# A change to a kernel

A Trainium2 kernel in raw Bass. Each change is traced through the code before it is run; then its result is given, and at the end why.

## The inputs

From the reference program:

~~~python
D_MODEL = 1024
BATCH = 1
SEQ = 512
DEPTH = 1
MEM_LEN = 256
RMS_EPS = 1e-6
SB_HEADS = 16
SB_HEAD_DIM = 64
SB_WIDTH = SB_HEADS * SB_HEAD_DIM
SB_BLOCK = 128
SSM_EXPAND = 2
SSM_INNER = SSM_EXPAND * D_MODEL
SSM_HEAD_DIM = 64
SSM_HEADS = SSM_INNER // SSM_HEAD_DIM
SSM_GROUPS = 4
SSM_STATE = 128
SSM_CONV = 4
SSM_CHUNK = 128
SSM_CONV_DIM = SSM_INNER + 2 * SSM_GROUPS * SSM_STATE
XA_HEADS = 4
XA_HEAD_DIM = D_MODEL // XA_HEADS
FFN_HIDDEN = ((8 * D_MODEL + 767) // 768) * 256
IN_SIZES = (SB_WIDTH, SB_WIDTH, SB_WIDTH, SSM_INNER, SSM_CONV_DIM, SSM_HEADS, D_MODEL, D_MODEL)
IN_WIDTH = 3 * SB_WIDTH + SSM_INNER + SSM_CONV_DIM + SSM_HEADS + 2 * D_MODEL
D_MIX = D_MODEL
ATT_HEADS = 8
ATT_KV_HEADS = 2
ATT_HEAD_DIM = 64
WINDOW = 128
ATT_BLOCK = 128
GLA_HEADS = 4
GLA_DK = 64
GLA_DV = 128
GLA_GATE_RANK = 16
GLA_TAU = 16.0
GLA_CHUNK = 64
PEER_HEADS = 8
PEER_QDIM = 256
N_KEYS = 128
N_EXPERTS = N_KEYS * N_KEYS
PEER_TOPK = 16
PEER_BLOCK = 128
NORM_EPS = 1e-6
def setup_inputs(seed=0):
    out = dict(first_inputs(seed))
    for name, value in second_inputs(seed + 1).items():
        if name != "x":
            out[name + "_2"] = value
    return out
def setup_inputs(seed=0):
    import zlib
    import numpy as np
    out = dict(_drawn_inputs(seed))
    spreads = {}
    factors = {'conv_b': 6.051,
     'g_ssm_norm': 4.271,
     'g_post_mix': 3.417,
     'g_pre_xa': 4.412,
     'g_mem': 2.973,
     'g_post_xa': 4.338,
     'g_pre_ffn': 4.05,
     'g_post_ffn': 5.765,
     'b_ada_2': 7.166,
     'norm1_w_2': 8.0,
     'attn_sinks_2': 35.856,
     'gla_gate_up_2': 2.737,
     'gla_gate_bias_2': 8.0,
     'gla_norm_w_2': 8.0,
     'norm2_w_2': 8.0,
     'peer_wq_2': 7.557,
     'peer_subkeys_2': 7.551,
     'peer_u_2': 8.0,
     'peer_v_2': 7.494,
     'final_norm_w_2': 7.352}
    for name, (base, spread) in spreads.items():
        noise = np.random.default_rng([zlib.crc32(name.encode()), seed]).standard_normal(out[name].shape)
        drawn = base * np.exp(spread * noise) if base else spread * noise
        out[name] = __import__('jax').numpy.asarray(drawn.astype(out[name].dtype))
    for name, factor in factors.items():
        out[name] = (out[name] * factor).astype(out[name].dtype)
    return out
~~~

## The kernel

This version passes the check below. Parts that the changes do not touch are left out, as marked.

~~~python
import numpy as np
import concourse.bass as bass
from concourse import mybir
F32 = mybir.dt.float32
F32R = mybir.dt.float32r
U32 = mybir.dt.uint32
ACT = mybir.ActivationFunctionType
ALU = mybir.AluOpType
AX = mybir.AxisListType.X
P = 128
D = 1024
T = 512
NT = T // P
KD = D // P
MEM = 256
EPS = 1e-6
KB = 1024
WK, WSLOTS = 2, 4
# ... lines 19 to 22 left out
KF = FFN // P
# ... lines 24 to 50 left out
C_IDENT, C_NEGGE, C_NEGONE, C_LE, C_GT, C_ONE = (P * i for i in range(6))
# ... lines 52 to 54 left out
C_END = C_IOTA + P
# ... lines 56 to 66 left out
V_PRE, V_MEM, V_XA, V_FFN, V_N1, V_N2, V_C = (KD * i for i in range(7))
V_SSM = 7 * KD
V_CB = V_SSM + 16
V_CW = V_CB + 24
V_BADA = V_CW + 96
V_GLAN = V_BADA + 48
V_END = V_GLAN + 1
R_DTB, R_ALOG, R_DSK, R_SINK = 0, 32, 64, 96
R_END = 104
def weight_stream(a):
    groups, chunks = [], []
    def group(name, w, segments, ktiles=KD, jobs=4, evac="av"):
        view = w.rearrange("(k p) n -> p k n", p=P)
        first = len(chunks)
        for k0 in range(0, ktiles, WK):
            kn = min(WK, ktiles - k0)
            chunks.append((len(groups), k0, kn, [(view[:, k0:k0 + kn, c0:c1], dst, c1 - c0) for c0, c1, dst in segments]))
        groups.append((name, first, len(chunks) - 1, jobs, evac))
# ... lines 85 to 92 stand in the diff
    plain("v", w_in, OFF_V, 2)
    plain("br", a["w_br_att"], 0, 2)
    plain("ga", w_in, OFF_GA, 2, evac="a")
    plain("xbc", w_in, OFF_XBC, 6, evac="a")
    group("dt", w_in, [(OFF_DT, OFF_DT + P, 0)], jobs=1, evac="a")
    plain("z", w_in, OFF_Z, 4, evac="a")
    plain("gs", w_in, OFF_GS, 2, evac="a")
    plain("bs", a["w_br_ssm"], 0, 2, 16, evac="v")
    plain("mix", a["w_mix_out"], 0, 2)
    plain("xk", a["w_xkv"], 0, 2)
    plain("xv", a["w_xkv"], 1024, 2)
    plain("xq", a["w_xq"], 0, 2)
# ... lines 105 to 112 stand in the diff
    group("in2", w_in2, [(OFF2_GK, OFF2_GK + 256, 0), (OFF2_AK + 64, OFF2_AK + 128, 256), (OFF2_AK, OFF2_AK + 64, 320),
                         (OFF2_GLR, OFF2_GLR + 16, 384)])
    group("in3", w_in2, [(OFF2_GV, OFF2_GV + 512, 0)])
    group("in4", w_in2, [(OFF2_GG, OFF2_GG + 512, 0)])
    plain("out", a["w_out_2"], 0, 2)
    plain("pq", a["peer_wq_2"], 0, 4, evac="a")
    return groups, chunks
def build_program(nc, a, out):
    from contextlib import ExitStack
    GROUPS, CHUNKS = weight_stream(a)
    G = {name: g for g, (name, *_) in enumerate(GROUPS)}
    acc_before = [sum(x[3] for x in GROUPS[:g]) for g in range(len(GROUPS) + 1)]
    act_evacs = [sum("a" in x[4] for x in GROUPS[:g]) for g in range(len(GROUPS) + 1)]
# ... lines 126 to 132 stand in the diff
        CONST = 16512
        WRAW = CONST + 10 * KB + 512
        WHI = WRAW + 16 * KB
        WLO = WHI + 16 * KB
        XRES = WLO + 16 * KB
        HA = XRES + 16 * KB
        HB = HA + 16 * KB
        M = HB + 16 * KB
        A = M + 16 * KB
        TT = A + 48 * KB
        def at(name, base, off_kb, shape, dt=F32):
            return nc.alloc_sbuf_tensor_at(name, shape, dt, offset=base + int(off_kb * KB))
        cst = at("cst", CONST, 0, [P, C_END])
        vec = at("vec", CONST, 8, [P, V_END])
# ... lines 147 to 150 left out
        ident = cst[:, C_IDENT:C_IDENT + P]
# ... lines 152 to 163 left out
        wraw = at("wraw", WRAW, 0, [P, WSLOTS, WK, 512])
        whi = at("whi", WHI, 0, [P, WSLOTS, WK, 512], F32R)
        wlo = at("wlo", WLO, 0, [P, WSLOTS, WK, 512], F32R)
# ... lines 167 to 169 left out
        u_out = at("u_out", HA, 0, [P, NT, D])
# ... lines 171 to 217 left out
        px = at("px", TT, 16, [P, 2, 4, MEM])
        ptx = at("ptx", TT, 0, [P, 8, T])
        guhi = at("guhi", M, 0, [P, KF, T], F32R)
        gulo = at("gulo", M, 44, [P, KF, T], F32R)
# ... lines 222 to 231 stand in the diff
        aq_t = at("aq_t", A, 0, [P, 4, T])
        ak_t = at("ak_t", A, 8, [P, T])
        ak_x = at("ak_x", A, 10, [P, T])
        av_t = at("av_t", A, 12, [P, T])
# ... lines 236 to 315 left out
        ps = ctx.enter_context(nc.psum_tensor("ps", [P, 8, 512], F32))
        def b4(bank, n=4):
            return ps[:, bank, :].rearrange("p (n c) -> p n c", n=n)
        consts_landed = sem("consts_landed")
        x_landed = sem("x_landed")
        landed = [sem(f"w_landed{j}") for j in range(WSLOTS)]
        w_hi = sem("w_hi")
        w_lo = sem("w_lo")
# ... lines 324 to 326 left out
        dve_evac = sem("dve_evac")
# ... lines 328 to 356 left out
        def s(name):
            if name not in S:
                S[name] = sem(name)
            return S[name]
# ... lines 361 to 369 left out
        def used(eng, n):
            if n in last_of_group:
                eng.wait_ge(acc_ready, acc_before[last_of_group[n] + 1])
            else:
                eng.wait_ge(w_used, open_chunks_before[n + 1])
        def acc_wait(eng, g, j):
            eng.wait_ge(acc_ready, acc_before[g] + j + 1)
        block = ctx.enter_context(nc.Block())
        NCHUNK = len(CHUNKS)
        def sync_program(sp):
            sp.dma_start(x_res[:], a["x"][0].rearrange("(i p) d -> p i d", p=P)).then_inc(x_landed, 16)
            sp.dma_start(cst[:], a["cst"]).then_inc(consts_landed, 16)
            sp.dma_start(vec[:], a["vec"]).then_inc(consts_landed, 16)
            sp.dma_start(row[:, 0:R_END], a["row"].broadcast_to((P, R_END))).then_inc(consts_landed, 16)
# ... lines 384 to 396 stand in the diff
                        sp.wait_ge(s("u_mm"), n + 1)
                    else:
                        sp.wait_ge(s("v_mm"), n - NKEYS + 1)
# ... lines 400 to 403 left out
                sp.dma_start(stream[m % STREAM][:].rearrange("p a b -> p (a b)"), tile).then_inc(landed[m % STREAM], 16)
                if m == NKEYS + 64:
                    sp.wait_ge(x_spilled, 32)
                    sp.dma_start(xf[:], x_kept).then_inc(x_landed, 16)
                    sp.dma_start(gate2f[:], gate2_kept).then_inc(x_landed, 16)
                    sp.dma_start(gfin[:], a["g_final"].broadcast_to((P, D))).then_inc(x_landed, 16)
            for i in range(NT):
                sp.wait_ge(s("out_ready"), i + 1)
                sp.dma_start(out[0].rearrange("(i p) d -> p i d", p=P)[:, i, :], yout[:, i, :]).then_inc(s("out_stored"), 16)
            sp.wait_ge(s("out_stored"), 16 * NT)
        def scalar_program(act):
            steps = [0]
            rounded = [0]
            def link(ins):
                steps[0] += 1
                ins.then_inc(act_step, 1)
                act.wait_ge(act_step, steps[0])
            def round_upto(n_last):
# ... lines 422 to 434 stand in the diff
                ins.then_inc(act_evac, 1)
            def to_features(dst, base_tile, scale=1.0, n=T):
                return lambda j, bank: act.activation(dst[:, base_tile + j, :], ps[:, bank, 0:n], ACT.Copy, scale=scale)
            def to_tokens(dst, half):
                return lambda j, bank: act.activation(dst[:, j, 512 * half:512 * half + 512], ps[:, bank, :], ACT.Copy)
# ... lines 440 to 454 left out
            def rms_round(r, gain):
                for k in range(KD):
                    act.wait_ge(tr_ready, KD * r + k + 1)
                    act.activation(hhi[:, k, :], ps[:, k, :], ACT.Copy, scale=vec[:, gain + k:gain + k + 1]).then_inc(h_hi, 1)
# ... lines 459 to 492 left out
            def round_heads(hp):
                act.wait_ge(o_ready, 2 * hp + 2)
                act.activation(ohi[:, hp, :], ps[:, 6 + hp % 2, :], ACT.Copy).then_inc(o_hi, 1)
# ... lines 496 to 507 left out
            def silu_tiles(f):
                dst = [xst, xst, xst, xst, b_t, c_t][f]
                for j in range(4):
# ... lines 511 to 513 left out
                    act.activation(dst[:, j, :], cacc[:, j, :], ACT.Silu, bias=vec[:, V_CB + 4 * f + j:V_CB + 4 * f + j + 1]).then_inc(s("xs_ready"), 1)
            def x_tokens(f):
                for j in range(2):
                    act.wait_ge(s("xtr_ready"), 4 * f + j + 1)
                    act.activation(xs[:, :, P * (4 * f + j):P * (4 * f + j + 1)], b4(4 * (G[f"xbc{f}"] % 2) + j), ACT.Copy).then_inc(s("xtok_ready"), 1)
            for f in range(6):
                if f == 0:
                    act.wait_ge(s("merged_done"), 8)
                def copy_raw(j, bank):
                    if f >= 1:
                        act.wait_ge(s("conv_ready"), 4 * f)
                    return act.activation(raw[:, j, 3:515], ps[:, bank, :], ACT.Copy)
                if 1 <= f <= 4:
                    round_upto(GROUPS[G[f"xbc{f}"]][2] + WSLOTS - 2)
# ... lines 528 to 533 stand in the diff
            act.wait_ge(s("dt_dve"), 1)
            link(act.activation(dtb[:], dta[:], ACT.Abs))
            link(act.activation(dtb[:], dtb[:], ACT.Exp, scale=-1.0))
            act.activation(dtb[:], dtb[:], ACT.Ln, bias=1.0).then_inc(s("dt_act"), 1)
            act.wait_ge(s("acs_ready"), 1)
            act.activation(eacs[:], b4(5)[:, :, 0:32], ACT.Exp)
            act.activation(ecd[:], b4(5)[:, :, 32:64], ACT.Exp)
            act.activation(dta[:], b4(5)[:, :, 32:64], ACT.Copy).then_inc(s("dt_act"), 1)
            act.wait_ge(s("dt_dve"), 3)
            act.activation(dtb[:], dtb[:], ACT.Exp).then_inc(s("dt_act"), 1)
            for u in range(16):
# ... lines 545 to 547 left out
                act.activation(btok[:, u % 2, :], ps[:, 4, P:2 * P], ACT.Copy).then_inc(s("btok_ready"), 1)
                act.wait_ge(s("seg_ready"), u + 1)
                act.activation(dec[:, u % 2, 0:4, :], b4(2 * (u % 2)), ACT.Exp)
                act.activation(dec[:, u % 2, 4:8, :], b4(2 * (u % 2) + 1), ACT.Exp).then_inc(s("dec_ready"), 1)
# ... lines 552 to 558 left out
            def gates_s(i):
                group(G[f"gs{i}"], range(4), lambda j, bank: act.activation(gate_s[:, 4 * i + j, :], ps[:, bank, :], ACT.Sigmoid))
# ... lines 561 to 563 left out
            for n in range(0, 16, 2):
                i, g = n % 4, n // 4
                ysl = xs[:, i, 512 * g:512 * g + 512]
                act.activation(ysl, ysl, ACT.Copy, scale=rstdy[:, n:n + 1]).then_inc(s("ysc_ready"), 1)
            gates_s(1)
# ... lines 569 to 575 stand in the diff
                    acc_wait(act, G["bs1"], 3)
                act.activation(ohi[:, k, :], merged[:, k, :], ACT.Copy).then_inc(o_hi, 1)
            act.dma_start(mem_s[:], a["mem"][0].rearrange("(i p) d -> p i d", p=P)).then_inc(s("vectors_landed"), 16)
            act.wait_ge(s("vectors_landed"), 16)
# ... lines 580 to 587 left out
            for k in range(KD):
                act.wait_ge(s("mtr_ready"), k + 1)
                act.activation(mhi[:, k, :], ps[:, k, 0:MEM], ACT.Copy, scale=vec[:, V_MEM + k:V_MEM + k + 1]).then_inc(s("m_hi"), 1)
            act.wait_ge(dve_evac, dve_evacs[G["mix1"] + 1])
# ... lines 592 to 601 left out
            for i in range(NT):
# ... lines 603 to 609 left out
                act.activation(ptx[:, 0:4, P * i:P * i + P], b4(4 + 2 * (i % 2)), ACT.Copy).then_inc(s("pt_act"), 1)
            for d in range(0, KD):
                act.wait_ge(s("ox_ready"), d + 1)
                act.activation(ohi[:, d, :], ps[:, d, :], ACT.Copy).then_inc(o_hi, 1)
            act.dma_start(grow[:], a["g_post_xa"].broadcast_to((P, D))).then_inc(grow_landed, 16)
            for i in range(2):
                group(G[f"xo{i}"], (0, 1), to_tokens(u_out, i))
            act.wait_ge(dve_evac, dve_evacs[G["xo1"] + 1])
            act.wait_ge(act_evac, act_evacs[G["xo1"] + 1])
# ... lines 619 to 626 stand in the diff
                    act.activation(guhi[:, 2 * f + j, :], gtmp[:, f % 2, j, :], ACT.Copy).then_inc(s("gu_hi"), 1)
            for f in range(11):
                def gate_up(j, bank):
                    if f >= 2:
# ... lines 631 to 644 stand in the diff
            sublayer_squares(2, u_out)
            rms_squares(3)
            for k in range(KD):
                act.wait_ge(s("aff_ready"), k + 1)
                act.activation(hhi[:, k, :], haff[:, k, :], ACT.Copy).then_inc(h_hi, 1)
            group(G["in0"], (0, 1), to_features(aq_t, 0, 0.125))
            group(G["in1"], (0, 1), lambda j, bank: act.activation([ak_t, av_t][j][:, :], ps[:, bank, :], ACT.Copy))
            group(G["in2"], (0, 1), to_features(gk_t, 0))
            group(G["in3"], (0, 1), to_tokens(gv_s, 0))
            group(G["in4"], (0, 1), to_tokens(gg_s, 0))
            for n in range(4):
                act.wait_ge(s("gates_mm"), n + 1)
                act.activation((gate1, gate2)[n // 2][:, 512 * (n % 2):512 * (n % 2) + 512], ps[:, 4 + n, :], ACT.Copy).then_inc(s("gates_done"), 1)
# ... lines 658 to 668 left out
            for b in range(NT):
                if b + 1 < NT:
                    sw_exp(b + 1)
                for n in range(4):
                    if n % 2 == 0:
# ... lines 674 to 677 left out
                        act.activation(sw_pt[:, 4 * n:4 * n + 4, :][:, m, :], b4(4 + n)[:, m, :], ACT.Copy).then_inc(s("sw_pta"), 1)
                act.wait_ge(s("sw_o"), b + 1)
                act.activation(hhi[:, 0:4, P * b:P * b + P], b4(4), ACT.Copy).then_inc(s("sw_ohi"), 1)
# ... lines 681 to 698 left out
            for c in range(NT):
                act.wait_ge(s("ktr_ready"), c + 1)
                act.activation(k_tok[:, c, :], ps[:, 4 + c, 0:256], ACT.Copy).then_inc(s("ktok_ready"), 1)
            act.activation(gg_s[:], gg_s[:], ACT.Silu).then_inc(s("sgg_ready"), 1)
            root(mpg[:])
            for f in range(4):
                act.wait_ge(s("gotr_ready"), f + 1)
                act.activation(hhi[:, 4 + f, :], ps[:, f, :], ACT.Copy, scale=vec[:, V_GLAN:V_GLAN + 1]).then_inc(s("go_hi"), 1)
# ... lines 707 to 709 left out
            for k in range(KD):
                act.wait_ge(s("aff_ready"), KD + k + 1)
                act.activation(hhi[:, k, :].rearrange("p (a t) -> p a t", a=2), haff2[:, :, k, :], ACT.Copy).then_inc(h_hi, 1)
# ... lines 713 to 717 left out
            for i in range(4):
                group(G[f"pq{i}"], range(4), query_tiles(i))
                if i == 0:
                    for n in range(2):
# ... lines 722 to 724 left out
                        act.activation(h2_s[:, n, 512:1024], ps[:, 4 * (1 - G["pq0"] % 2) + 2 * n + 1, :], ACT.Copy).then_inc(s("h2_ready"), 1)
# ... lines 726 to 729 left out
                act.activation(sc0[:, 2 * i:2 * i + 2, :, :].rearrange("p a b c -> p (a b c)"), ps[:, b0, :], ACT.Copy).then_inc(s("sc_ready"), 1)
# ... lines 731 to 754 left out
            act.activation(slot_t[:].rearrange("p a t -> p (a t)"), ps[:, 2:4, :].rearrange("p a b -> p (a b)")[:, 0:3 * ND], ACT.Copy).then_inc(s("slots_ready"), 1)
# ... lines 756 to 772 left out
            for i, t in enumerate((0, 2, 3, 1)):
# ... lines 774 to 777 left out
        def gpsimd_program(pool):
            rests = [0]
            def rest_upto(n_last):
# ... lines 781 to 792 stand in the diff
            def mask_logs(h):
                pool.wait_ge(sp_ready, h + 1)
                for view, n in ((sb_p[:, h % 2, :].rearrange("p (n c) -> p n c", c=256)[:, 0::2, 0:P], 3), (sb_p[:, h % 2, 896:1024], 1)):
                    pattern = [[0, n], [1, P]] if n > 1 else [[1, P]]
                    pool.affine_select(out=view, in_=view, compare_op=ALU.is_gt, fill=0.0, base=0, pattern=pattern,
                                       channel_multiplier=-1).then_inc(sp_masked, 1)
            def mask_weights(h):
                pool.wait_ge(w_ready, h + 1)
                for view, n in ((sb_w[:, h % 2, :].rearrange("p (n c) -> p n c", c=256)[:, 0::2, 0:P], 3), (sb_w[:, h % 2, 896:1024], 1)):
                    pattern = [[0, n], [1, P]] if n > 1 else [[1, P]]
                    pool.affine_select(out=view, in_=view, compare_op=ALU.is_gt, fill=0.0, base=0, pattern=pattern,
# ... lines 804 to 813 left out
            for u in range(16):
# ... lines 815 to 817 left out
                pool.tensor_tensor(segl[:, u % 2], gt.unsqueeze(1).to_broadcast([P, 8, P]),
                                   adt[:, c, 8 * g:8 * g + 8].unsqueeze(2).to_broadcast([P, 8, P]), ALU.mult).then_inc(s("segl_ready"), 1)
# ... lines 820 to 822 left out
                pool.tensor_tensor(xd[:, u % 2], xg, dtt[:, c, 8 * g:8 * g + 8].unsqueeze(2).to_broadcast([P, 8, SSM_P]), ALU.mult)
                pool.tensor_tensor(xe[:, u % 2], xg, dtw[:, c, 8 * g:8 * g + 8].unsqueeze(2).to_broadcast([P, 8, SSM_P]), ALU.mult).then_inc(s("xde_ready"), 1)
                pool.wait_ge(s("xde_ready"), u + 1)
                pool.tensor_tensor(xg, xg, row[:, R_DSK + 8 * g:R_DSK + 8 * g + 8].unsqueeze(2).to_broadcast([P, 8, SSM_P]), ALU.mult).then_inc(s("dx_ready"), 1)
            after("gs0")
# ... lines 828 to 830 left out
                ysl = xs[:, i, 512 * g:512 * g + 512]
                pool.tensor_scalar(ysl, ysl, rstdy[:, n:n + 1], None, ALU.mult).then_inc(s("ysc_ready"), 1)
            after("bs1")
# ... lines 834 to 840 stand in the diff
            pool.tensor_tensor(q_in[:], gl_q[:], gq_t[:], ALU.mult).then_inc(s("qin_ready"), 1)
            pool.wait_ge(s("gla_act"), 3)
            pool.tensor_tensor(k_out[:], gl_k[:], gk_t[:], ALU.mult).then_inc(s("kout_ready"), 1)
# ... lines 844 to 850 left out
            after("out1")
# ... lines 852 to 892 left out
        def tensor_program(pe):
            def transpose(dst, src):
                return pe.transpose(dst, src, ident)
            def evacuated(name):
# ... lines 897 to 915 stand in the diff
                            pe.matmul(dst, lh, rh, start=k == 0, stop=False)
                            pe.matmul(dst, lh, rl, start=False, stop=False)
                            ins = pe.matmul(dst, ll, rh, start=False, stop=k == ktiles - 1)
                        if n == last:
# ... lines 920 to 936 stand in the diff
                pe.wait_ge(xn_ready, NT * (r + 1))
                for k in range(KD):
                    for i in range(NT):
# ... lines 940 to 944 left out
            for name in ("q0", "q1", "k0", "k1"):
                features(G[name], hh, hl)
# ... lines 947 to 950 left out
            def scores(h):
# ... lines 952 to 954 left out
                for b in (0, 1, 3, 2):
                    bank, off, n = place[b]
# ... lines 957 to 959 left out
            def tails(h):
                pe.wait_ge(sp_masked, 2 * h + 2)
                p_off = [0, 512, 1024, 896]
                for b in range(4):
                    bank, off, n = place[b]
# ... lines 965 to 1013 left out
            pe.matmul(b4(5)[:, :, 32:64], cst[:, C_ONE:C_ONE + P], adt[:], start=True, stop=True).then_inc(s("acs_ready"), 1)
# ... lines 1015 to 1075 left out
            for i in range(2):
                g = G[f"xv{i}"]
                def pick(j, slot, kk, k):
                    t, c = slice(P * (j // 2), P * (j // 2) + P), slice(256 * (j % 2), 256 * (j % 2) + 256)
                    return mhi[:, k, t], mlo[:, k, t], whi[:, slot, kk, c], wlo[:, slot, kk, c], ps[:, 4 * (g % 2) + j, 0:256]
# ... lines 1081 to 1111 left out
                    ins = pe.matmul(ps[:, d, :], vx[:, mt, P * d:P * d + P], ptx[:, 2 * h + mt, :], start=mt == 0, stop=mt == 1)
                ins.then_inc(s("ox_ready"), 1)
            pe.wait_ge(o_hi, 16 + KD)
            pe.wait_ge(o_lo, 16 + KD)
# ... lines 1116 to 1136 stand in the diff
            features(G["in2"], hh, hl, cols=lambda j: [(0, 128), (128, 256), (256, 384), (384, 400)][j])
            tokens(G["in3"], hhi, hlo)
            tokens(G["in4"], hhi, hlo)
            evacuated("in4")
            pe.wait_ge(s("gdiag_ready"), 2)
            for n in range(4):
                pe.matmul(ps[:, 4 + n, :], cst[:, C_ONE:C_ONE + P], gdiag[:, n // 2, 4 * (n % 2):4 * (n % 2) + 4, :],
# ... lines 1144 to 1266 left out
            for n in range(NKEYS):
                j, count = tile_count(n)
                pe.wait_ge(landed[j], count)
# ... lines 1270 to 1292 left out
            for n in range(NKEYS):
                j, count = tile_count(NKEYS + n)
                pe.wait_ge(landed[j], count)
# ... lines 1296 to 1300 left out
        def vector_program(v):
            steps = [0]
            def link(ins):
                steps[0] += 1
                ins.then_inc(dve_step, 1)
                v.wait_ge(dve_step, steps[0])
            def col(base, k):
                return vec[:, base + k:base + k + 1]
            def group(g, jobs, evac):
                for j in jobs:
                    acc_wait(v, g, j)
                    ins = evac(j, 4 * (g % 2) + j)
                ins.then_inc(dve_evac, 1)
            def to_features(dst, base_tile, scale=None, n=T):
                def evac(j, bank):
# ... lines 1316 to 1319 left out
            def to_tokens(dst, half):
                return lambda j, bank: v.tensor_copy(dst[:, j, 512 * half:512 * half + 512], ps[:, bank, :])
# ... lines 1322 to 1344 left out
            def affine(r, mod):
                for k in range(KD):
                    v.wait_ge(tr_ready, KD * r + k + 1)
                    v.tensor_scalar(haff[:, k, :], ps[:, k, :], modc[:, 24 * mod + 8 + k:24 * mod + 9 + k], modc[:, 24 * mod + k:24 * mod + k + 1],
                                    ALU.mult, ALU.add).then_inc(s("aff_ready"), 1)
                for k in range(KD):
                    v.wait_ge(h_hi, KD * r + k + 1)
                    v.tensor_tensor(hlo[:, k, :], haff[:, k, :], hhi[:, k, :].bitcast(F32), ALU.subtract).then_inc(h_ready, 1)
            def add_sublayer(r, name, u):
                v.wait_ge(grow_landed, 16 * (r + 1))
                for i in range(NT):
                    v.wait_ge(usq_ready, NT * r + i + 1)
                    if i == NT - 1:
                        v.tensor_scalar(meps, ssq, 1.0 / D, EPS, ALU.mult, ALU.add).then_inc(root_in, 1)
# ... lines 1359 to 1361 left out
                for i in range(NT):
                    v.scalar_tensor_tensor(x_res[:, i, :], u[:, i, :], rstd[:, i:i + 1], x_res[:, i, :], ALU.mult, ALU.add).then_inc(x_ready, 1)
# ... lines 1364 to 1381 left out
            def rest_heads(hp):
                v.wait_ge(o_hi, hp + 1)
                v.tensor_tensor(olo[:, hp, :], ps[:, 6 + hp % 2, :], ohi[:, hp, :].bitcast(F32), ALU.subtract).then_inc(o_lo, 1)
# ... lines 1385 to 1394 left out
            v.wait_ge(dve_evac, dve_evacs[G["br1"] + 1])
# ... lines 1396 to 1401 left out
            def x_tokens(f):
                for j in range(2, 4):
                    v.wait_ge(s("xtr_ready"), 4 * f + j + 1)
                    v.tensor_copy(xs[:, :, P * (4 * f + j):P * (4 * f + j + 1)], b4(4 * (G[f"xbc{f}"] % 2) + j)).then_inc(s("xtok_ready"), 1)
# ... lines 1406 to 1423 left out
            v.tensor_tensor(dta[:], b4(6)[:, :, 0:32], row[:, R_DTB:R_DTB + 32].unsqueeze(1).to_broadcast([P, NT, 32]), ALU.add).then_inc(s("dt_dve"), 1)
# ... lines 1425 to 1428 left out
            v.tensor_tensor(adt[:], dtt[:], nega.unsqueeze(1).to_broadcast([P, NT, 32]), ALU.mult).then_inc(s("dt_dve"), 1)
            v.wait_ge(s("dt_act"), 3)
            v.tensor_tensor(dtb[:], dta[:], b4(5)[:, :, 0:32], ALU.subtract).then_inc(s("dt_dve"), 1)
            v.wait_ge(s("dt_act"), 4)
            v.tensor_tensor(dtw[:], dtt[:], dtb[:], ALU.mult).then_inc(s("dt_dve"), 1)
            def inside(u):
                v.wait_ge(s("btok_ready"), u + 1)
                v.tensor_tensor(cbm[:, u % 2, :], ps[:, 4, 0:P], cst[:, C_LE:C_LE + P], ALU.mult).then_inc(s("cbm_ready"), 1)
                v.wait_ge(s("dec_ready"), u + 1)
                v.wait_ge(s("cbm_ready"), u + 1)
                v.tensor_tensor(dec[:, u % 2], dec[:, u % 2], cbm[:, u % 2, :].unsqueeze(1).to_broadcast([P, 8, P]), ALU.mult).then_inc(s("wmat_ready"), 1)
            inside(0)
            for u in range(16):
# ... lines 1442 to 1450 left out
                elif c < 3:
                    v.wait_ge(s("state_ready"), 3 * g + c)
                    link(v.tensor_tensor(st, st, ecd[:, c, hs].unsqueeze(2).to_broadcast([P, 8, SSM_P]), ALU.mult))
                    v.tensor_tensor(state[:], state[:], ps[:, 7, :], ALU.add).then_inc(s("state_ready"), 1)
                ys = ysum[:, u % 2]
                if c:
                    link(v.tensor_tensor(ys, b8(6), eacs[:, c, hs].unsqueeze(2).to_broadcast([P, 8, SSM_P]), ALU.mult))
                    v.tensor_tensor(ys, ys, b8(5), ALU.add).then_inc(s("yadd_ready"), 1)
# ... lines 1459 to 1463 left out
                v.tensor_tensor(xg, xg, ys, ALU.add).then_inc(s("y_done"), 1)
            for i in range(4):
# ... lines 1466 to 1470 left out
                for j in range(NT):
                    ysl = xs[:, j, 512 * i:512 * i + 512]
                    n = 4 * i + j
                    v.tensor_tensor_reduce(ztmp[:, i % 2, j, :], ysl, ysl, 1.0, 0.0, ALU.mult, ALU.add, ssqy[:, n:n + 1]).then_inc(s("yz_done"), 1)
# ... lines 1475 to 1477 left out
            for f in range(16):
                v.wait_ge(s("yhi_ready"), f + 1)
                v.scalar_tensor_tensor(ylo[:, f, :].rearrange("p (i t) -> p i t", i=NT), b4(f % 8), col(V_SSM, f), yhi[:, :, P * f:P * f + P].bitcast(F32),
                                       ALU.mult, ALU.subtract).then_inc(s("ylo_ready"), 1)
            for i in range(2):
# ... lines 1483 to 1485 left out
                v.wait_ge(dve_evac, dve_evacs[g + 1])
                for k in range(4 * i, 4 * i + 4):
                    v.tensor_tensor(merged[:, k, :], merged[:, k, :], gate_s[:, k, :], ALU.add).then_inc(s("merged_s"), 1)
            for k in range(KD):
                v.wait_ge(o_hi, 8 + k + 1)
                v.tensor_tensor(olo[:, k, :], merged[:, k, :], ohi[:, k, :].bitcast(F32), ALU.subtract).then_inc(o_lo, 1)
# ... lines 1492 to 1497 left out
            for k in range(KD):
                v.wait_ge(s("m_hi"), k + 1)
                v.scalar_tensor_tensor(mlo[:, k, :], ps[:, k, 0:MEM], col(V_MEM, k), mhi[:, k, :].bitcast(F32), ALU.mult, ALU.subtract).then_inc(s("m_lo"), 1)
# ... lines 1501 to 1517 left out
            for i in range(NT):
# ... lines 1519 to 1523 left out
                v.tensor_tensor(px[:, i % 2], px[:, i % 2], srec[:, p4].unsqueeze(2).to_broadcast([P, XA_HEADS, MEM]), ALU.mult).then_inc(s("px_ready"), 1)
                v.wait_ge(s("ptr_ready"), 2 * i + 2)
                v.tensor_copy(ptx[:, 4:8, P * i:P * i + P], b4(5 + 2 * (i % 2))).then_inc(s("pt_dve"), 1)
            for d in range(KD):
                v.wait_ge(o_hi, 16 + d + 1)
                v.tensor_tensor(olo[:, d, :], ps[:, d, :], ohi[:, d, :].bitcast(F32), ALU.subtract).then_inc(o_lo, 1)
            for i in range(2):
                group(G[f"xo{i}"], (2, 3), to_tokens(u_out, i))
# ... lines 1532 to 1559 stand in the diff
            group(G["in0"], (2, 3), to_features(aq_t, 0, 0.125))
            group(G["in1"], (2, 3), to_features(gq_t, -2, 0.125))
            link(v.memset(glr_t[:], 1.0))
            group(G["in2"], (2, 3), lambda j, bank: v.tensor_copy(ak_x[:, :], ps[:, bank, :]) if j == 2 else v.tensor_copy(glr_t[0:16, :], ps[0:16, bank, :]))
            group(G["in3"], (2, 3), to_tokens(gv_s, 0))
            group(G["in4"], (2, 3), to_tokens(gg_s, 0))
            for mod in range(2):
                v.tensor_tensor(gdiag[:, mod], ident.unsqueeze(1).to_broadcast([P, KD, P]),
                                modc[:, 24 * mod + 16:24 * mod + 24].unsqueeze(2).to_broadcast([P, KD, P]), ALU.mult).then_inc(s("gdiag_ready"), 1)
            v.wait_ge(s("avtr_ready"), 1)
            v.tensor_copy(av_s[:], b4(0)).then_inc(s("av_ready"), 1)
            def sw_max(b):
# ... lines 1572 to 1585 left out
                v.tensor_tensor(st[:, 24:32], row[:, R_SINK:R_SINK + 8], st[:, 0:8], ALU.subtract).then_inc(s("sw_max"), 1)
            sw_max(0)
            for b in range(NT):
# ... lines 1589 to 1595 left out
                v.tensor_tensor(sw[:, :, lo:], sw[:, :, lo:], srec.unsqueeze(2).to_broadcast([P, 8, 256 - lo]), ALU.mult).then_inc(s("sw_p"), 1)
                if b:
                    v.wait_ge(s("sw_o"), b)
                for n in (1, 3):
                    v.wait_ge(s("sw_tr"), 4 * b + n + 1)
                    m = slice(1, 4, 2) if b == 0 else slice(0, 4)
                    v.tensor_copy(sw_pt[:, 4 * n:4 * n + 4, :][:, m, :], b4(4 + n)[:, m, :]).then_inc(s("sw_ptd"), 1)
                v.wait_ge(s("sw_ohi"), b + 1)
                v.tensor_tensor(hlo[:, 0:4, P * b:P * b + P], b4(4), hhi[:, 0:4, P * b:P * b + P].bitcast(F32), ALU.subtract).then_inc(s("sw_olo"), 1)
# ... lines 1605 to 1607 left out
            for t2 in range(2):
                for c in range(NT):
                    v.tensor_tensor_scan(b_cs[:, t2, P * c:P * c + P], cst[:, C_ONE:C_ONE + P], la_t[:, t2, P * c:P * c + P], 0.0, ALU.mult, ALU.add).then_inc(s("bcs_ready"), 1)
            v.wait_ge(s("bcs_ready"), 8)
            b_chunks = b_cs[:].rearrange("p a (c l) -> p (a c) l", c=NT)
            v.tensor_tensor(gl_d[:].rearrange("p a (c l) -> p (a c) l", c=NT), b_chunks[:, :, P - 1:P].to_broadcast([P, 8, P]), b_chunks, ALU.subtract).then_inc(s("bd_ready"), 1)
            def level_difference(lv):
                half = 1 << lv
                view = b_cs[:].rearrange("p a (n l) -> p (a n) l", l=2 * half)
                v.tensor_tensor(gl_ds[lv % 2][:].rearrange("p a (n l) -> p (a n) l", l=2 * half), view,
                                view[:, :, half - 1:half].to_broadcast([P, T // half, 2 * half]), ALU.subtract).then_inc(s("gd_ready"), 1)
            v.wait_ge(s("gla_act"), 3)
            def level_masks(lv):
                mask = cst[:, C_GLA + P * lv:C_GLA + P * lv + P] if lv < LEVELS else ident
                mask = mask.unsqueeze(1).to_broadcast([P, NT, P])
                for h in range(GLA_HEADS):
                    v.wait_ge(s("att_ready"), 4 * lv + h + 1)
                    if lv == 0:
                        v.tensor_tensor(gl_a[:, h], b4(h), mask, ALU.mult).then_inc(s("att_masked"), 1)
                    else:
                        v.tensor_tensor(gl_ms[h][:], b4(h), mask, ALU.mult).then_inc(s("att_masked"), 1)
                        if h:
                            v.wait_ge(s("att_masked"), 4 * lv + h)
                            v.tensor_tensor(gl_a[:, h - 1], gl_a[:, h - 1], gl_ms[h - 1][:], ALU.add).then_inc(s("att_added"), 1)
                if lv:
                    v.wait_ge(s("att_masked"), 4 * lv + 4)
                    v.tensor_tensor(gl_a[:, 3], gl_a[:, 3], gl_ms[3][:], ALU.add).then_inc(s("att_added"), 1)
# ... lines 1635 to 1674 left out
            for f in range(4):
                v.wait_ge(s("go_hi"), f + 1)
                v.scalar_tensor_tensor(hlo[:, 4 + f, :], ps[:, f, :], col(V_GLAN, 0), hhi[:, 4 + f, :].bitcast(F32), ALU.mult, ALU.subtract).then_inc(s("go_lo"), 1)
# ... lines 1678 to 1680 left out
            v.wait_ge(dve_evac, dve_evacs[G["out1"] + 1])
# ... lines 1682 to 1684 left out
            for i in range(NT):
                v.tensor_tensor(x_res[:, i, :], x_res[:, i, :], u2[:, i, :], ALU.add).then_inc(x_ready, 1)
            rms_scale(4)
            for k in range(KD):
                v.wait_ge(tr_ready, KD * 4 + k + 1)
                v.tensor_scalar(haff2[:, :, k, :], ps[:, k, :].rearrange("p (a t) -> p a t", a=2), modc[:, 32 + k:33 + k], modc[:, 24 + k:25 + k],
                                ALU.mult, ALU.add).then_inc(s("aff_ready"), 1)
            for k in range(KD):
                v.wait_ge(h_hi, KD * 4 + k + 1)
                v.tensor_tensor(hlo[:, k, :].rearrange("p (a t) -> p a t", a=2), haff2[:, :, k, :],
                                hhi[:, k, :].rearrange("p (a t) -> p a t", a=2).bitcast(F32), ALU.subtract).then_inc(h_ready, 1)
# ... lines 1696 to 1753 left out
            def next_row():
# ... lines 1755 to 1770 left out
                acc = row_sums(k % 2)
# ... lines 1772 to 1792 left out
            def mix(b):
                v.wait_ge(s("mix_mm"), b + 1)
                view = hg[:, :, 4 * b:4 * b + 4]
# ... lines 1796 to 1828 left out
            for i in range(2):
                acc = ps[:, 2 * i:2 * i + 2, :].rearrange("p a b -> p (a b)")
# ... lines 1831 to 1853 left out
def lay_out(inputs):
    i = {k: np.asarray(v) for k, v in inputs.items()}
    def cols(v):
        return v.reshape(-1, P).T
    ada = i["b_ada_2"].reshape(6, D)
# ... lines 1859 to 1886 left out
~~~

## The check

Each version is built for the chip and then run in the instruction-level simulator with its race detector on. The run must end, and the outputs must be finite and agree with the reference within bounds. A version can fail by a data race, a semaphore race, a deadlock, NaN or inf, wrong values, a read of memory that it has not written, or a refusal by the build. The simulator fills memory that was never written with NaN and refuses most reads of bytes that still belong to an earlier tile.

## Change 1, to the kernel above

~~~diff
--- before.py
+++ after.py
@@ -85,8 +85,10 @@
     def plain(name, w, c0, n, ktiles=KD, jobs=4, evac="av"):
         for i in range(n):
             group(f"{name}{i}", w, [(c0 + 512 * i, c0 + 512 * i + 512, 0)], ktiles, jobs, evac)
-    def plain_at(name, w, i):
-        group(f"{name}{i}", w, [(512 * i, 512 * i + 512, 0)], jobs=1, evac="v")
+    def vector_chunks(w, i):
+        view = w.rearrange("(k p) n -> p k n", p=P)
+        for k0 in range(0, KD, WK):
+            chunks.append((None, k0, WK, [(view[:, k0:k0 + WK, 512 * i:512 * i + 512], 0, 512)]))
     w_in, w_in2 = a["w_in"], a["w_in_2"]
     plain("q", w_in, OFF_Q, 2)
     plain("k", w_in, OFF_K, 2)
@@ -105,8 +107,8 @@
     plain("xo", a["w_xo"], 0, 2)
     for i in range(11):
         group(f"gu{i}", a["w_gu"], [(256 * i, 256 * i + 256, 0), (FFN + 256 * i, FFN + 256 * i + 256, 256)])
-        plain_at("ada", a["w_ada_2"], i)
-    plain_at("ada", a["w_ada_2"], 11)
+        vector_chunks(a["w_ada_2"], i)
+    vector_chunks(a["w_ada_2"], 11)
     plain("dn", a["w_down"], 0, 2, KF)
     group("in0", w_in2, [(OFF2_AQ, OFF2_AQ + 512, 0)])
     group("in1", w_in2, [(OFF2_AK, OFF2_AK + 512, 0)])
@@ -126,7 +128,15 @@
     dve_evacs = [sum("v" in x[4] for x in GROUPS[:g]) for g in range(len(GROUPS) + 1)]
     last_of_group = {x[2]: g for g, x in enumerate(GROUPS)}
     landed_count = [16 * sum(len(CHUNKS[m][3]) for m in range(n % WSLOTS, n + 1, WSLOTS)) for n in range(len(CHUNKS))]
-    open_chunks_before = [sum(m not in last_of_group for m in range(n)) for n in range(len(CHUNKS) + 1)]
+    plain = [c[0] is not None for c in CHUNKS]
+    open_chunks_before = [sum(plain[m] and m not in last_of_group for m in range(n)) for n in range(len(CHUNKS) + 1)]
+    plain_before = [sum(plain[:n]) for n in range(len(CHUNKS) + 1)]
+    vector_before = [n - m for n, m in enumerate(plain_before)]
+    vector_order = [n for n in range(len(CHUNKS)) if not plain[n]]
+    def ahead(n):
+        return min([m for m in range(n + 1, len(CHUNKS)) if plain_before[m + 1] == plain_before[n + 1] + WSLOTS] or [len(CHUNKS) - 1])
+    def slot_before(n):
+        return max([m for m in range(n % WSLOTS, n, WSLOTS) if plain[m]], default=None)
     with ExitStack() as ctx:
         def sem(name):
             return ctx.enter_context(nc.semaphore(name))
@@ -222,10 +232,8 @@
         gtmp = at("gtmp", TT, 24, [P, 2, 2, T])
         gate1 = at("gate1", M, 0, [P, D])
         gate2 = at("gate2", M, 4, [P, D])
-        modx = at("modx", TT, 32, [P, 4, P])
+        mod_acc = at("mod_acc", TT, 32, [P, 2, 512])
         gdiag = at("gdiag", TT, 0, [P, 2, KD, P])
-        chi = at("chi", CONST, 9.5 + 448 / KB, [P, KD], F32R)
-        clo = at("clo", CONST, 9.5 + 864 / KB, [P, KD], F32R)
         modc = stat[:, 136:184]
         csil = row[:, R_END:R_END + 8]
         haff = at("haff", TT, 0, [P, KD, T])
@@ -384,13 +392,16 @@
             for n in range(NCHUNK):
                 _, _, kn, segments = CHUNKS[n]
                 if n >= WSLOTS:
-                    sp.wait_ge(w_lo, n - WSLOTS + 1)
+                    if plain[n - WSLOTS]:
+                        sp.wait_ge(w_lo, plain_before[n - WSLOTS + 1])
+                    else:
+                        sp.wait_ge(s("vector_used"), vector_before[n - WSLOTS + 1])
                 for src, dst, width in segments:
                     sp.dma_start(wraw[:, n % WSLOTS, 0:kn, dst:dst + width], src).then_inc(landed[n % WSLOTS], 16)
             sp.wait_ge(tr_ready, KD * 5)
             for m in range(2 * NKEYS):
                 if m < STREAM:
-                    sp.wait_ge(w_hi, max(range(m, NCHUNK, WSLOTS)) + 1)
+                    sp.wait_ge(w_hi, plain_before[max(range(m, NCHUNK, WSLOTS)) + 1])
                 else:
                     n = m - STREAM
                     if n < NKEYS:
@@ -422,13 +433,15 @@
                 while rounded[0] <= min(n_last, NCHUNK - 1):
                     n = rounded[0]
                     kn = CHUNKS[n][2]
+                    rounded[0] += 1
+                    if not plain[n]:
+                        continue
                     act.wait_ge(landed[n % WSLOTS], landed_count[n])
-                    if n >= WSLOTS:
-                        used(act, n - WSLOTS)
+                    if slot_before(n) is not None:
+                        used(act, slot_before(n))
                     act.activation(whi[:, n % WSLOTS, 0:kn, :], wraw[:, n % WSLOTS, 0:kn, :], ACT.Copy).then_inc(w_hi, 1)
-                    rounded[0] += 1
             def group(g, jobs, evac):
-                round_upto(GROUPS[g][2] + WSLOTS)
+                round_upto(ahead(GROUPS[g][2]))
                 for j in jobs:
                     acc_wait(act, g, j)
                     ins = evac(j, 4 * (g % 2) + j)
@@ -528,6 +541,8 @@
                     x_tokens(f - 1)
                 group(G[f"xbc{f}"], range(4), copy_raw)
                 silu_tiles(f)
+                if f == 0:
+                    act.activation(csil, vec[:, V_C:V_C + KD], ACT.Silu)
             group(G["dt"], (0,), lambda j, bank: act.activation(dt_t[:, :], ps[:, bank, :], ACT.Copy))
             act.preload_act_table_set("natural_log_exp_and_others")
             act.activation(nega, row[:, R_ALOG:R_ALOG + 32], ACT.Exp).then_inc(s("dt_act"), 1)
@@ -569,7 +584,7 @@
             for f in range(16):
                 act.wait_ge(s("ytr_ready"), f + 1)
                 act.activation(yhi[:, :, P * f:P * f + P], b4(f % 8), ACT.Copy, scale=vec[:, V_SSM + f:V_SSM + f + 1]).then_inc(s("yhi_ready"), 1)
-            round_upto(GROUPS[G["bs1"]][2] + WSLOTS)
+            round_upto(ahead(GROUPS[G["bs1"]][2]))
             for k in range(KD):
                 act.wait_ge(s("merged_s"), k + 1)
                 if k == 0:
@@ -619,8 +634,6 @@
             sublayer_squares(1, u_out)
             rms_squares(2)
             rms_round(2, V_FFN)
-            link(act.activation(csil, vec[:, V_C:V_C + KD], ACT.Silu))
-            act.activation(chi[:], csil, ACT.Copy).then_inc(s("c_ready"), 1)
             def round_gu(f):
                 for j in range(2):
                     act.wait_ge(dve_evac, dve_evacs[G[f"gu{f}"] + 1])
@@ -631,14 +644,11 @@
                         act.wait_ge(s("gu_lo"), 2 * (f - 1))
                     return act.activation(gtmp[:, f % 2, j, :], ps[:, bank, :], ACT.Silu)
                 group(G[f"gu{f}"], (0, 1), gate_up)
-                round_upto(GROUPS[G[f"ada{f}"]][2] + 2)
                 round_gu(f)
-                round_upto(GROUPS[G[f"ada{f}"]][2] + WSLOTS)
-            round_upto(GROUPS[G["ada11"]][2] + WSLOTS)
             for i in range(2):
                 group(G[f"dn{i}"], (0, 1), to_tokens(u_out, i))
                 if i == 0:
-                    act.wait_ge(s("mod_done"), 1)
+                    act.wait_ge(s("mod_out"), 13)
                     act.dma_start(grow[:], a["g_post_ffn"].broadcast_to((P, D))).then_inc(grow_landed, 16)
             act.wait_ge(dve_evac, dve_evacs[G["dn1"] + 1])
             act.wait_ge(act_evac, act_evacs[G["dn1"] + 1])
@@ -781,12 +791,14 @@
                 while rests[0] <= min(n_last, NCHUNK - 1):
                     n = rests[0]
                     kn = CHUNKS[n][2]
-                    pool.wait_ge(w_hi, n + 1)
+                    rests[0] += 1
+                    if not plain[n]:
+                        continue
+                    pool.wait_ge(w_hi, plain_before[n + 1])
                     pool.tensor_tensor(wlo[:, n % WSLOTS, 0:kn, :], wraw[:, n % WSLOTS, 0:kn, :],
                                        whi[:, n % WSLOTS, 0:kn, :].bitcast(F32), ALU.subtract).then_inc(w_lo, 1)
-                    rests[0] += 1
             def after(name):
-                rest_upto(GROUPS[G[name]][2] + WSLOTS)
+                rest_upto(ahead(GROUPS[G[name]][2]))
             rest_upto(WSLOTS - 1)
             pool.wait_ge(consts_landed, 48)
             after("v1")
@@ -834,7 +846,7 @@
             after("mix1")
             after("xq1")
             after("xo1")
-            after("ada11")
+            after("gu10")
             after("dn1")
             after("in4")
             pool.wait_ge(s("gla_act"), 2)
@@ -897,19 +909,23 @@
                 g = G[name]
                 pe.wait_ge(act_evac, act_evacs[g + 1])
                 pe.wait_ge(dve_evac, dve_evacs[g + 1])
-            def project(g, pick, between=None, behind=1):
+            def project(g, pick, between=None, behind=1, lead=None):
                 name, first, last, jobs, _ = GROUPS[g]
                 if g >= 2:
                     pe.wait_ge(act_evac, act_evacs[g - 1])
                     pe.wait_ge(dve_evac, dve_evacs[g - 1])
+                if lead is not None:
+                    lead(4 * (g % 2) + 3)
                 ktiles = CHUNKS[last][1] + CHUNKS[last][2]
                 for n in range(first, last + 1):
                     _, k0, kn, _ = CHUNKS[n]
                     if between is not None and n == first + behind:
                         between()
-                    pe.wait_ge(w_hi, n + 1)
-                    pe.wait_ge(w_lo, n + 1)
+                    pe.wait_ge(w_hi, plain_before[n + 1])
+                    pe.wait_ge(w_lo, plain_before[n + 1])
                     for j in range(jobs):
+                        if lead is not None and n == first and j == 3:
+                            pe.wait_ge(s("mod_out"), leads[0])
                         for kk in range(kn):
                             k = k0 + kk
                             lh, ll, rh, rl, dst = pick(j, n % WSLOTS, kk, k)
@@ -920,17 +936,17 @@
                             ins.then_inc(acc_ready, 1)
                     if n != last:
                         ins.then_inc(w_used, 1)
-            def features(g, xh, xl, n=T, cols=lambda j: (P * j, P * j + P), between=None, behind=1):
+            def features(g, xh, xl, n=T, cols=lambda j: (P * j, P * j + P), between=None, behind=1, lead=None):
                 def pick(j, slot, kk, k):
                     c0, c1 = cols(j)
                     dst = ps[0:c1 - c0, 4 * (g % 2) + j, 0:n]
                     return whi[:, slot, kk, c0:c1], wlo[:, slot, kk, c0:c1], xh(k), xl(k), dst
-                project(g, pick, between, behind)
-            def tokens(g, xh, xl):
+                project(g, pick, between, behind, lead)
+            def tokens(g, xh, xl, lead=None):
                 def pick(j, slot, kk, k):
                     t = slice(P * j, P * j + P)
                     return xh[:, k, t], xl[:, k, t], whi[:, slot, kk, :], wlo[:, slot, kk, :], ps[:, 4 * (g % 2) + j, :]
-                project(g, pick)
+                project(g, pick, lead=lead)
             hh, hl = (lambda k: hhi[:, k, :]), (lambda k: hlo[:, k, :])
             oh, ol = (lambda k: ohi[:, k, :]), (lambda k: olo[:, k, :])
             def transpose_normed(r):
@@ -1116,21 +1132,20 @@
             for i in range(2):
                 tokens(G[f"xo{i}"], ohi, olo)
             transpose_normed(2)
-            def modulation(i):
-                g = G[f"ada{i}"]
-                def pick(j, slot, kk, k):
-                    return (chi[:, k:k + 1].to_broadcast([P, P]), clo[:, k:k + 1].to_broadcast([P, P]),
-                            whi[:, slot, kk, :], wlo[:, slot, kk, :], ps[:, 4 * (g % 2), :])
-                project(g, pick)
-            pe.wait_ge(s("cb_lo"), 1)
+            leads = [0]
+            def modulation(bank):
+                i = leads[0]
+                leads[0] += 1
+                pe.wait_ge(s("vector_used"), 4 * (i + 1))
+                for c in range(4):
+                    ins = pe.matmul(ps[:, bank, c:c + 1], mod_acc[:, i % 2, P * c:P * c + P], cst[:, C_ONE:C_ONE + 1], start=True, stop=True)
+                ins.then_inc(s("mod_mm"), 1)
             for f in range(11):
-                features(G[f"gu{f}"], hh, hl)
-                modulation(f)
-            modulation(11)
+                features(G[f"gu{f}"], hh, hl, lead=modulation if f else None)
             pe.wait_ge(s("gu_hi"), KF)
             pe.wait_ge(s("gu_lo"), KF)
             for i in range(2):
-                tokens(G[f"dn{i}"], guhi, gulo)
+                tokens(G[f"dn{i}"], guhi, gulo, lead=modulation)
             transpose_normed(3)
             features(G["in0"], hh, hl)
             features(G["in1"], hh, hl)
@@ -1532,28 +1547,50 @@
             add_sublayer(1, "xo", u_out)
             rms_scale(2)
             rms_rest(2, V_FFN)
-            v.wait_ge(s("c_ready"), 1)
-            v.tensor_tensor(clo[:], csil, chi[:].bitcast(F32), ALU.subtract).then_inc(s("cb_lo"), 1)
-            def modulation(i):
-                group(G[f"ada{i}"], (0,), lambda j, bank: v.tensor_tensor(modx[:], b4(bank), ident.unsqueeze(1).to_broadcast([P, 4, P]), ALU.mult))
-                v.wait_ge(dve_evac, dve_evacs[G[f"ada{i}"] + 1])
-                link(v.tensor_reduce(modc[:, 4 * i:4 * i + 4], modx[:], AX, ALU.add))
+            def modulation_sum(i):
+                if i >= 2:
+                    v.wait_ge(s("mod_mm"), i - 1)
+                acc = mod_acc[:, i % 2, :]
+                for n in vector_order[4 * i:4 * i + 4]:
+                    k0 = CHUNKS[n][1]
+                    v.wait_ge(landed[n % WSLOTS], landed_count[n])
+                    for kk in range(WK):
+                        if k0 + kk == 0:
+                            ins = v.tensor_scalar(acc, wraw[:, n % WSLOTS, kk, :], csil[:, 0:1], None, ALU.mult)
+                        else:
+                            ins = v.scalar_tensor_tensor(acc, wraw[:, n % WSLOTS, kk, :], csil[:, k0 + kk:k0 + kk + 1], acc, ALU.mult, ALU.add)
+                        if kk == 0:
+                            link(ins)
+                    ins.then_inc(s("vector_used"), 1)
+                    v.wait_ge(s("vector_used"), vector_before[n + 1])
+            def modulation_out(i, name):
+                v.wait_ge(s("mod_mm"), i + 1)
+                v.tensor_copy(modc[:, 4 * i:4 * i + 4], ps[:, 4 * (G[name] % 2) + 3, 0:4]).then_inc(s("mod_out"), 1)
             for f in range(11):
                 g = G[f"gu{f}"]
+                modulation_sum(f)
+                if f == 10:
+                    modulation_sum(11)
+                if f < 10:
+                    acc_wait(v, g, 3)
+                    modulation_out(f, f"gu{f + 1}")
                 v.wait_ge(act_evac, act_evacs[g + 1])
                 group(g, (2, 3), lambda j, bank: v.tensor_tensor(gtmp[:, f % 2, j - 2, :], gtmp[:, f % 2, j - 2, :], ps[:, bank, :], ALU.mult))
                 for j in range(2):
                     v.wait_ge(s("gu_hi"), 2 * f + j + 1)
                     v.tensor_tensor(gulo[:, 2 * f + j, :], gtmp[:, f % 2, j, :], guhi[:, 2 * f + j, :].bitcast(F32), ALU.subtract).then_inc(s("gu_lo"), 1)
-                modulation(f)
-            modulation(11)
-            v.tensor_tensor(modc, modc, vec[:, V_BADA:V_BADA + 48], ALU.add).then_inc(s("mod_done"), 1)
-            v.wait_ge(s("mod_done"), 1)
-            for mod, gain in enumerate((V_N1, V_N2)):
-                mc = modc[:, 24 * mod + 8:24 * mod + 16]
-                link(v.scalar_tensor_tensor(mc, mc, 1.0, vec[:, gain:gain + 8], ALU.add, ALU.mult))
-            for i in range(2):
-                group(G[f"dn{i}"], (2, 3), to_tokens(u_out, i))
+            modulation_out(10, "dn0")
+            def finish_modulation():
+                modulation_out(11, "dn1")
+                v.wait_ge(s("mod_out"), 12)
+                v.tensor_tensor(modc, modc, vec[:, V_BADA:V_BADA + 48], ALU.add).then_inc(s("mod_out"), 1)
+                v.wait_ge(s("mod_out"), 13)
+                for mod, gain in enumerate((V_N1, V_N2)):
+                    mc = modc[:, 24 * mod + 8:24 * mod + 16]
+                    link(v.scalar_tensor_tensor(mc, mc, 1.0, vec[:, gain:gain + 8], ALU.add, ALU.mult))
+            group(G["dn0"], (2, 3), to_tokens(u_out, 0))
+            finish_modulation()
+            group(G["dn1"], (2, 3), to_tokens(u_out, 1))
             add_sublayer(2, "dn", u_out)
             rms_scale(3)
             affine(3, 0)
~~~

### Trace

1. Hunks in order.
- `weight_stream`: `vector_chunks` appends chunks with group `None`, four per call, one segment each. The 12 `ada` groups vanish.
- Tables: `plain`, `open_chunks_before`, `plain_before`, `vector_before`, `vector_order`, `ahead`, `slot_before`.
- Buffers: `mod_acc` [P,2,512] at TT+32 replaces `modx`; `chi` and `clo` go.
- Sync: slot release by `w_lo` (plain) or `vector_used` (vector); the later stream wait is rescaled.
- ScalarE: rounding skips vector chunks; `csil` moves to xbc `f == 0`; the `c_ready` producer goes; the `grow` DMA waits `mod_out` 13.
- GpSimd: rests skip vector chunks; `after("gu10")`.
- TensorE: `lead`, writing columns 0..3 of bank 4*(g%2)+3; `mod_mm`; a `mod_out` wait before job 3.
- VectorE: `modulation_sum`, `modulation_out`, `finish_modulation`.

2. Space. With offsets in KiB from CONST: WRAW 10.5, M 106.5, A 122.5, TT 170.5. `mod_acc` takes 2*512*4 = 4096 bytes and ends at 206.5 KiB. 16512 + 211456 = 227968 bytes, below the 229376 that the Trainium skill's SBUF page gives per partition. It fits with 1408 bytes over.
Neighbours in that phase: KF = 2816/128 = 22, so `guhi` is M+0..44 and `gulo` M+44..88, which is TT-16 KiB-relative TT+0..24 at its end (TT = M+64). `gtmp` is TT+24..32. `mod_acc` at TT+32..36 touches none of them. Older users of TT+34..36 may stand in left-out lines; the first write comes after `rms_rest(2, V_FFN)` on VectorE.

3. Chunk slots. Ordinary groups have 4 chunks and bs groups 8, so gu0 starts at slot 0. Order: gu0 (slots 0..3), vector 0 (0..3), gu1, vector 1, ..., gu10, vector 10, vector 11, dn0 (11 chunks).
Can sync overwrite a slot that is still read? Vector 0 chunk 0 waits `w_lo` at `plain_before[gu0 chunk 0 + 1]`; GpSimd increments that after waiting `w_hi`, so both readers of `wraw` are done. gu1 chunk 0 waits `vector_used` 1, incremented by the second operation on that chunk; the first is waited by `link`. Vector 11 chunk 0 waits `vector_used` 41; dn0 chunk 0 waits 45. All covered.
`whi` reuse: gu1 chunk 0 has `slot_before` = gu0 chunk 0, so `used` waits `w_used` with vector chunks excluded. PE increments `w_used` only for non-last plain chunks, so the counts agree; a last chunk uses `acc_ready`.
`landed`: gu adds 32, vector 16, matching `landed_count`. A slot's next DMA follows consumption of the previous chunk, so another chunk's increments cannot fill a count.

4. Is `csil` ready? It is written after `silu_tiles(0)`, whose bias reads `vec`, and ScalarE used `vec` in `rms_round` before that. It has no increment, but later ScalarE instructions increment `xs_ready`, `dt_act` and `act_evac`, and VectorE waits on these well before gu0. The Trainium skill's tensor-engine page states ScalarE is strict FIFO. The row DMA writes only `row[:, 0:R_END]`, so it leaves columns 104..111 alone. A left-out writer there cannot be checked; the name is the tile's own tail. The SiLU set is in use at that point, and `c_ready`, `cb_lo` lose producer and printed waiter together.

5. VectorE read-after-write on `acc`. The vector page warns that the drain does not protect consecutive operations. For chunk k0 = 0: `tensor_scalar` then `link`; then `scalar_tensor_tensor` reads `acc`, increments `vector_used` and VectorE waits `vector_before[n + 1]`. The same alternation holds for k = 2..7, so every operation is followed by a wait. Write after PE read: i = 2 waits `mod_mm` 1, meaning slot 0's modulation 0 completed; i = 11 waits 10, meaning modulation 9. Both correct.

6. The modulation matmul. lhsT is `mod_acc[:, i % 2, P*c:P*c+P]` (128x128), rhs a [128,1] ones column, output `ps[:, bank, c:c+1]`. It sums over partitions and places weight column 512i+128c+m at partition m, column c. `modc[:, 4i + c]` is that layout. All operands are F32 in SBUF, and the output is fp32 in PSUM.
Do four `start=True` writes into one bank destroy earlier columns? The PSUM page says bits are cleared, data kept; no column is accumulated again afterwards. Closed.

7. Bank ordering. At gu1 `project` waits the evacuations through xo1, two groups back; then the lead writes bank 4*(g%2)+3. Transposes also used these banks, but `vector_used` 4 comes after VectorE's `rms_rest`, which itself consumes `h_hi`. VectorE copies the four columns from gu1's bank 3 and increments `mod_out` to 1; PE jobs 0..2 use other banks, and job 3 waits `mod_out` `leads[0]` = 1. At gu6 the wait is 6, at dn1 12. No overlap of reader and job 3.
Removing the ada groups makes consecutive gu groups alternate parity. Twelve is even, so dn keeps its old parity. For gu f, `project` waits evacuation of gu f-2, the previous holder of those banks, on both engines.

8. Does the loop deadlock? f = 0: VectorE sums vector 0 after gu0 is rounded and rested; this releases gu1's slots; ScalarE in group gu0 rounds gu1 as gu0 chunks are used; VectorE waits acc gu0 and `mod_mm` 1, and PE at gu1 needs only xo1 evacuations and `vector_used` 4. Met.
f = 5: `modulation_sum(5)` waits `mod_mm` 4, produced at the gu4 lead. `modulation_out(5)` waits `mod_mm` 6, produced at the gu6 lead, which needs gu4 evacuated, already done by VectorE in its f = 4 trip. It does not need gu5 evacuated, so no cycle. ScalarE's gu6 rounding needs vector 5, consumed first by VectorE in this trip.
f = 10: sums 10 and 11; sum 11 waits `mod_mm` 10, from the gu10 lead, which needs gu8 evacuations and `vector_used` 40. Met. ScalarE's group gu10 rounds dn0 chunks 0..3, which need vector 11 used; VectorE has not yet waited on `act_evac` of gu10. Met.

9. The tail. PE waits `gu_hi` and `gu_lo` 22 before dn0; VectorE completes `gu_lo` before `modulation_out(10, "dn0")`, so `mod_mm` 11 arrives. PE job 3 of dn0 waits `mod_out` 11, which that copy gives. VectorE then takes dn0 jobs 2 and 3, and `finish_modulation` waits `mod_mm` 12 from the dn1 lead, which needs only gu10 evacuations and `vector_used` 48. It reaches `mod_out` 12, then 13. ScalarE waits 13 only after its dn0 evacuation and after rounding dn1 chunks 0..3, so PE's lead is not blocked. `modc` is biased after waiting 12 and scaled after waiting 13, with `link` on each scale. `affine` follows.

10. Rounding bounds. `ahead` of gu10's last chunk is dn0 chunk 3; of xo1's last, gu0's last; near the end it falls back to the last chunk. GpSimd goes straight from `after("xo1")` to `after("gu10")`, resting each plain chunk as `w_hi` arrives. The stream's wait for the final slot chunk, a plain pq chunk, rescales to `plain_before` correctly. Whether a left-out line still awaits `mod_done` cannot be seen; every printed use is replaced.

11. No failing step was found. The riskiest access is VectorE's copy of `ps[:, bank 3, 0:4]` while PE has already begun the same group; `pe.wait_ge(s("mod_out"), leads[0])` before job 3 closes it. The slot handover is closed by the `vector_used` wait in sync. The forecast is a pass, with left-out aliases of TT+34..36 as the main residue.

Verdict before the run: it passes the check (chance of passing: 85 in 100).

### Result

The version passed the check. It also gave the right result on a Trainium2 chip.

## Why change 1 passed

A near version deadlocked:

~~~text
DeadlockException: Deadlock detected!
simulate(): machine quiescent with 20 timeline(s) still parked — deadlock:
  core 0 I-13752: parked on SemWait { wait: SyncWait { sync_type: semaphore, id: 185, ant_name: Some("mod_mm"), wait_mode: sem_ge_imm, wait_value: Some(11), wait_reg: None }, receive_overhead_ns: 7 }
  core 0 I-18940: parked on SemWait { wait: SyncWait { sync_type: semaphore, id: 111, ant_name: Some("dve_evac"), wait_mode: sem_ge_imm, wait_value: Some(31), wait_reg: None }, receive_overhead_ns: 8 }
[cut]
~~~

From that version to this one:

~~~diff
--- before.py
+++ after.py
@@ -1572,6 +1572,7 @@
                 if f == 10:
                     modulation_sum(11)
-                acc_wait(v, g, 3)
-                modulation_out(f, f"gu{f + 1}" if f < 10 else "dn0")
+                if f < 10:
+                    acc_wait(v, g, 3)
+                    modulation_out(f, f"gu{f + 1}")
                 v.wait_ge(act_evac, act_evacs[g + 1])
                 group(g, (2, 3), lambda j, bank: v.tensor_tensor(gtmp[:, f % 2, j - 2, :], gtmp[:, f % 2, j - 2, :], ps[:, bank, :], ALU.mult))
@@ -1579,4 +1580,5 @@
                     v.wait_ge(s("gu_hi"), 2 * f + j + 1)
                     v.tensor_tensor(gulo[:, 2 * f + j, :], gtmp[:, f % 2, j, :], guhi[:, 2 * f + j, :].bitcast(F32), ALU.subtract).then_inc(s("gu_lo"), 1)
+            modulation_out(10, "dn0")
             def finish_modulation():
                 modulation_out(11, "dn1")
~~~

The easiest place to break is the handover from gu10 to dn0. Before dn0, PE executes `pe.wait_ge(s("gu_hi"), KF)` and `pe.wait_ge(s("gu_lo"), KF)`, with KF = 22, and only then `tokens(G[f"dn{i}"], guhi, gulo, lead=modulation)`, whose lead raises `mod_mm` to 11. The last two `gu_lo` increments come from VectorE in trip f = 10.

So VectorE must finish that trip before it waits for `mod_mm` 11. `if f < 10:` skips the early wait, and `modulation_out(10, "dn0")` stands after the loop. For f < 10 no such cycle exists: the next group's lead needs evacuations only through group f - 1.

The near version called `modulation_out` in trip 10 too, ahead of the gu10 evacuation. Its message shows a wait on `mod_mm` for 11, which is that call, and a wait on `dve_evac` for 31. By count, 31 is `dve_evacs[G["gu10"] + 1]`, so the second is likely ScalarE's wait in `round_gu(10)`. The circle follows: VectorE needs PE's dn0 lead, the lead needs `gu_hi` and `gu_lo` at 22, and those need VectorE's evacuation. The rule comes from the code; the message confirms it.

The trace in hindsight. Step 9 decided it: "VectorE completes `gu_lo` before `modulation_out(10, "dn0")`" is the order that the near version broke. Step 11 ranks the bank-3 copy as riskiest; step 9 already covers the deadlock risk.

Step 2 is false in one phrase: "TT-16 KiB-relative TT+0..24". With TT = M+64, `gulo` at M+44..88 runs from TT-20 to TT+24 KiB; the conclusion about `mod_acc` stands.

Steps 2, 4 and 10 left doubts on omitted lines: older users of TT+34..36, a writer of the `csil` columns, and a leftover `mod_done` wait. The pass settles these for the simulated run; the result on a Trainium2 chip was also right.

To carry over. When a result is produced by a matrix step placed at the head of the next group, check at the last loop trip what the tensor queue waits for before that head, and that the engine awaiting the result has already supplied it.
